# A change to a kernel

A Trainium2 kernel in raw Bass. Each change is traced through the code before it is run; then its result is given, and at the end why.

## The inputs

From the reference program:

~~~python
D_MODEL = 1024
BATCH = 1
SEQ = 256
DEPTH = 2
D_MIX = D_MODEL
HEAD_DIM = 64
N_Q_HEADS = 8
N_KV_HEADS = 2
GQA_GROUP = N_Q_HEADS // N_KV_HEADS
D_ATTN = N_Q_HEADS * HEAD_DIM
D_KV = N_KV_HEADS * HEAD_DIM
WINDOW = 128
ATT_BLOCK = 128
N_BUCKETS = 32
MAX_DISTANCE = 128
D_CONV = D_MIX // 4
CONV_WIDTH = 3
D_SGU = D_MIX // 4
SGU_GROUPS = 4
SGU_GROUP_DIM = D_SGU // SGU_GROUPS
SGU_CHUNK = 128
IN_SPLITS = (D_ATTN, D_KV, D_KV, D_CONV, D_CONV, D_CONV, D_SGU, D_SGU)
D_IN = D_ATTN + 2 * D_KV + 3 * D_CONV + 2 * D_SGU
PEER_HEADS = 8
PEER_TOPK = 16
N_KEYS = 128
N_EXPERTS = N_KEYS * N_KEYS
PEER_QDIM = 256
PEER_HALF = PEER_QDIM // 2
PEER_TOKEN_BLOCK = 128
EPS = 1e-6
NEG_INF = -1e30
CHUNK = 64
N_MIXERS = 2
N_GLA_LAYERS = (DEPTH + 1) // 2
N_LRU_LAYERS = DEPTH // 2
GLA_HEADS = 4
GLA_DK = D_MODEL // 2 // GLA_HEADS
GLA_DV = D_MODEL // GLA_HEADS
GLA_QK = GLA_HEADS * GLA_DK
GLA_VD = GLA_HEADS * GLA_DV
GLA_GATE_RANK = 16
GLA_GATE_TAU = 16.0
LRU_WIDTH = D_MODEL
def setup_inputs(seed=0):
    out = dict(first_inputs(seed))
    for name, value in second_inputs(seed + 1).items():
        if name != "x":
            out[name + "_2"] = value
    return out
def setup_inputs(seed=0):
    import zlib
    import numpy as np
    out = dict(_drawn_inputs(seed))
    spreads = {}
    factors = {'norm2_g': 3.172,
     'q_norm_g': 4.447,
     'k_norm_g': 3.824,
     'attn_sink': 12.035,
     'sgu_b': 13.806,
     'lru_b_r_2': 30.224,
     'lru_b_i_2': 8.0,
     'gla_b_gate_2': 3.655,
     'gla_norm_g_2': 3.745}
    for name, (base, spread) in spreads.items():
        noise = np.random.default_rng([zlib.crc32(name.encode()), seed]).standard_normal(out[name].shape)
        drawn = base * np.exp(spread * noise) if base else spread * noise
        out[name] = __import__('jax').numpy.asarray(drawn.astype(out[name].dtype))
    for name, factor in factors.items():
        out[name] = (out[name] * factor).astype(out[name].dtype)
    return out
~~~

## The kernel

This version passes the check below. Parts that the changes do not touch are left out, as marked.

~~~python
from contextlib import ExitStack
import numpy as np
import concourse.bass as bass
from concourse import mybir
P = 128
D = 1024
KT = D // P
T = 256
TB = T // P
DEPTH = 2
LAYERS = 2 * DEPTH
EPS = 1e-6
# ... lines 13 to 21 left out
BUCKETS, MAX_DIST = 32, 128
PH, TOPK, NKEYS = 8, 16, 128
EXPERTS, FE = 16, 512
GH, GDK, GDV, CHUNK, GRANK = 4, 128, 256, 64, 16
CONV2 = 4
SLOT = 16 * P
RING = 2
BANKS = 4
ADA_RING = 7
ADA_FIRST = KT
ADA_EXTRA_AT = 4096
ADA_PARTS = 3
ADA_SLOTS = ADA_PARTS * KT
EXP_SLOTS = 6
CAP = 64
LANE = 32
OVER = 12
PAIRS = EXPERTS // 2
TILES = PAIRS + OVER * LANE // P
PLACES = TILES * P
OWN = EXPERTS * EXP_SLOTS
EXTRA = OVER * EXP_SLOTS
LOADS = OWN + EXTRA
NS = 14
# ... lines 46 to 51 stand in the diff
        nonlocal s, u
        slot[name], unit[name] = s, u
        s += slots
        u += units
    for l in range(LAYERS):
# ... lines 57 to 93 left out
        if l < DEPTH:
            stage(("spare", l), 0, 1 if u % BANKS == 1 else 0)
            stage(("pq", l), 8, 2 * PH + 2)
            stage(("h1", l), 0, 2)
            stage(("picked", l), 0, 2 * TB)
        else:
# ... lines 100 to 106 stand in the diff
SLOT_OF, UNIT_OF = plan()
def pieces(l):
    return ((l, 1), (l, 2)) + (((l + 1, 0),) if l + 1 < LAYERS else ())
def before_of(l):
    return KT + ADA_SLOTS * l
# ... lines 112 to 121 left out
COLS = {}
# ... lines 123 to 136 left out
ROOM = 24576
# ... lines 138 to 141 left out
SLOT_AT = tuple(("wide", 2048 * i) for i in range(7)) + tuple(("arena", 2048 * i) for i in range(7))
ROWS = (TOP, TOP, TOP + 4096, TOP + 6144)
L1 = dict(bias=0, sgw=2048, qk=2560, v=3840, suv=4096, cb=5120, cc=5632, z=6144, yc=6660, kT=7172,
          vn=7428, lg=12288, pp=14336, pT=16384, qT=19456, ya=20480, ys=21504, sq2=22016, sq3=22528,
          rc=23552, tmp=23808)
FIRST_CONST = 2560
GLA_CONST = 512 + 256 + 512 + 128
# ... lines 149 to 162 stand in the diff
    return [tuple(OWN + 4 * EXP_SLOTS * (p - PAIRS) + 4 * s + j for j in range(4)) for s in range(EXP_SLOTS)]
def x_count(i):
    return sum(4 if n % 2 else 6 if n <= 2 * DEPTH else 8 for n in range(1, i + 1))
def pair_count(i, s):
    if i % 2:
        return x_count(i - 1) + s + 1
    return x_count(i - 1) + (2 * s + 2 if i > 2 * DEPTH else (2, 3, 5, 6)[s])
def uses_before(l, i):
    m = (l - DEPTH) * LOADS + i
    return m // NE
def landings_to(l, i, extra):
    at = ((l - DEPTH) * LOADS + i) % NE
    return sum(1 for n in range((l - DEPTH) * LOADS + i + 1) if n % NE == at and (n % LOADS >= OWN) == extra)
def program(nc, x, w, experts, ada, small, first_const, gla_const, keys, rows, out):
    with ExitStack() as ctx:
        def sb(name, shape, dt=F32):
            return ctx.enter_context(nc.sbuf_tensor(name, shape, dt))
        def sem(name):
            return ctx.enter_context(nc.semaphore(name))
        ring = sb("ring", [P, RING, SLOT])
# ... lines 183 to 189 stand in the diff
        cact = sb("cact", [P, 2, KT])
        rstd = sb("rstd", [P, T])
        ident = sb("ident", [P, P])
        iota = sb("iota", [P, TOPK])
        count = sb("count", [P, OVER * LANE])
        before = sb("before", [P, P])
        zeros = sb("zeros", [P, 512], BF16)
        extra_of = sb("extra_of", [P, 2 * OVER], U32)
        ones = sb("ones", [P, P])
        one = sb("one", [P, 1])
        eps = sb("eps", [P, 1])
        st = sb("st", [P, 6, 32])
        tv = sb("tv", [P, 16, TOPK])
        ti = sb("ti", [P, 16, TOPK], U32)
        tf = sb("tf", [P, 16, TOPK])
        bv = sb("bv", [P, TOPK])
        bp = sb("bp", [P, 3, TOPK], U32)
# ... lines 207 to 209 left out
        gate = sb("gate", [P, HB, TOPK])
        gate_sum = sb("gate_sum", [P, HB])
        dots = sb("dots", [P, PICKS])
        wgt = sb("wgt", [P, 2, GROUP])
        psr = sb("psr", [P, 16])
        sel = tf[:, :, :].rearrange("p (r a) k -> p r (a k)", a=2)
        seli = ti[:, 0:2, 0:8]
        later = sb("later", [P, P])
        chunk_of = sb("chunk_of", [P, 2])
        units = ctx.enter_context(nc.psum_tensor("units", [P, BANKS * 512], F32))
        accs = ctx.enter_context(nc.psum_tensor("accs", [P, 4 * 512], F32))
        unit = [units[:, 512 * i:512 * (i + 1)] for i in range(BANKS)]
        acc = [accs[:, 512 * i:512 * (i + 1)] for i in range(4)]
        slot_landed = [sem(f"slot_landed{i}") for i in range(RING)]
        slot_read = [sem(f"slot_read{i}") for i in range(RING)]
        first_landed = [sem(f"first_landed{i}") for i in range(ADA_FIRST)]
        ada_landed = [sem(f"ada_landed{i}") for i in range(ADA_RING)]
        ada_read, ada_row = sem("ada_read"), sem("ada_row")
        exp_landed = [sem(f"exp_landed{i}") for i in range(NE)]
        extra_landed = [sem(f"extra_landed{i}") for i in range(NE)]
# ... lines 230 to 235 stand in the diff
        x_landed, cols_landed, const_landed = sem("x_landed"), sem("cols_landed"), sem("const_landed")
        consts_made = sem("consts_made")
        c_ready = sem("c_ready")
        x_ready, sq_ready, hx_ready, h_ready = (
            sem("x_ready"), sem("sq_ready"), sem("hx_ready"), sem("h_ready"))
        acc_full, o_full = sem("acc_full"), sem("o_full")
        bias_masked = sem("bias_masked")
        qk_var, qk_std, qk_ready = sem("qk_var"), sem("qk_std"), sem("qk_ready")
        yc_ready, yc_sq, yc_std = sem("yc_ready"), sem("yc_sq"), sem("yc_std")
        vn_var, vn_std, vn_ready = sem("vn_var"), sem("vn_std"), sem("vn_ready")
        lg_ready, exp_done = sem("lg_ready"), sem("exp_done")
        ys_var, ys_std, ys_ready = sem("ys_var"), sem("ys_std"), sem("ys_ready")
        ya_var, ya_std, ya_ready = sem("ya_var"), sem("ya_std"), sem("ya_ready")
        m_ready = sem("m_ready")
        best_ready, gate_exp, gate_ready, idx_ready = (
            sem("best_ready"), sem("gate_exp"), sem("gate_ready"), sem("idx_ready"))
        row_landed = [sem(f"row_landed{i}") for i in range(NS)]
        dot_done, diag_ready, row_done = sem("dot_done"), sem("diag_ready"), sem("row_done")
        half_done = sem("half_done")
        keys_landed, h0_full, picked_read = sem("keys_landed"), sem("h0_full"), sem("picked_read")
        z_ready, soft_done, la_ready, kd_ready = (
            sem("z_ready"), sem("soft_done"), sem("la_ready"), sem("kd_ready"))
        o_var, o_std, o_ready = sem("o_var"), sem("o_std"), sem("o_ready")
        xc_ready, lam_abs, lam_exp, lam_ready = sem("xc_ready"), sem("lam_abs"), sem("lam_exp"), sem("lam_ready")
        tanh_done, m_sq, m_root = sem("tanh_done"), sem("m_sq"), sem("m_root")
        stored = sem("stored")
        def room(at, *shape):
            n = int(np.prod(shape))
            v = arena[:, at:at + n]
            if len(shape) == 2:
                v = v.rearrange("p (a b) -> p a b", b=shape[1])
# ... lines 267 to 272 stand in the diff
            at, n = COLS[name]
            return cols[:, at:at + n] if i is None else cols[:, at + i:at + i + 1]
        mT = room(MT, KT, T)
        sq = room(SQ, KT, T)
        hT = room(H, KT, T)
        S = room(TOP, TB, 2 * PH, P)
        queries = room(QT, 4, 512)
        diag = room(DIAG, 2 * GROUP, P)
        class Steps:
            def __init__(self, eng, s):
                self.eng, self.sem, self.n, self.base = eng, s, 0, 0
            def __call__(self, ins):
                self.n += 1
                ins.then_inc(self.sem, 1)
            def sync(self, back=0):
                self.eng.wait_ge(self.sem, self.base + (self.n - back))
# ... lines 289 to 296 left out
        def wait_full(eng, u, it=None, per=0):
            eng.wait_ge(unit_full[u % BANKS], upto(u // BANKS + 1, it, per // BANKS))
        def wait_taken(eng, u, it=None, per=0):
            eng.wait_ge(unit_taken[u % BANKS], upto(u // BANKS + 1, it, per // BANKS))
        def bank(u):
            return unit[u % BANKS]
        def wait_slot(eng, n):
            eng.wait_ge(slot_landed[n % RING], 16 * (n // RING + 1))
        def ada_piece(i):
            if i == ADA_FIRST - 1:
                return arena[:, ADA_EXTRA_AT:ADA_EXTRA_AT + SLOT]
            at = (i if i < ADA_FIRST else i - ADA_FIRST) % ADA_RING * SLOT
# ... lines 309 to 311 left out
        def row_slot(i):
            where, at = SLOT_AT[i % NS]
            return (wide if where == "wide" else arena)[:, at:at + 2 * D]
        def exp_slot(l, i):
            where, at = EXP_AT[((l - DEPTH) * LOADS + i) % NE]
# ... lines 317 to 321 left out
        def _(sp):
# ... lines 323 to 360 left out
        def _(pool):
            g = nc.gpsimd
            steps = Steps(pool, pool_step)
            def ada_loads(first, end):
                for i in range(first, end):
                    pool.wait_ge(ada_read, i - (ADA_RING if i >= ADA_FIRST + ADA_RING else ADA_FIRST) + 1)
                    pool.dma_start(ada_piece(i), ada[i]).then_inc(
                        ada_landed[(i - ADA_FIRST) % ADA_RING], 16)
# ... lines 369 to 374 stand in the diff
                    if uses_before(l, i):
                        pool.wait_ge(exp_read[at], uses_before(l, i))
                    p, (s, half) = i // (2 * EXP_SLOTS), divmod(i % (2 * EXP_SLOTS), 2)
                    pool.dma_start(exp_slot(l, i), experts[l - DEPTH, 2 * p + half, s]).then_inc(exp_landed[at], 16)
# ... lines 379 to 387 left out
            steps(g.memset(ident[:, :], 0.0))
            steps(g.memset(before[:, :], 1.0 / D))
            steps(g.memset(zeros[:, :], 0.0))
            steps(g.iota(count[:, :], pattern=[[1, OVER * LANE]], base=1, channel_multiplier=0,
# ... lines 392 to 412 left out
            g.memset(one[:, :], 1.0).then_inc(consts_made, 1)
            pool.wait_ge(consts_made, 1)
# ... lines 415 to 426 left out
            pool.dma_start(arena[:, 0:FIRST_CONST], first_const[0]).then_inc(const_landed, 16)
# ... lines 428 to 431 left out
            for l in range(LAYERS):
                if l:
                    pool.wait_ge(x_ready, x_count(2 * l))
                if 0 < l < DEPTH:
                    pool.dma_start(arena[:, 0:FIRST_CONST], first_const[l]).then_inc(const_landed, 16)
                    pool.dma_start(keys_sb[:, :, :], keys[l]).then_inc(keys_landed, 16)
                elif l == DEPTH:
                    pool.dma_start(arena[:, 0:GLA_CONST], gla_const).then_inc(const_landed, 16)
# ... lines 440 to 450 left out
        def _(pe):
            mm = nc.tensor.matmul
            def open_bank(u, it=None, per=0):
                if u >= BANKS:
                    wait_taken(pe, u - BANKS, it, per)
# ... lines 456 to 486 left out
            def transposes(u, srcs):
                open_bank(u)
                for i, a in enumerate(srcs):
                    ins = nc.tensor.transpose(bank(u)[:, i * P:(i + 1) * P], a, ident[:, :])
                ins.then_inc(unit_full[u % BANKS], 1)
            def norm(i):
# ... lines 493 to 500 left out
                ins.then_inc(unit_full[u % BANKS], 1)
            def ada_slots(n):
                for i in range(ada_at[0], ada_at[0] + n):
                    l, part, k = i // ADA_SLOTS, i % ADA_SLOTS // KT, i % KT
# ... lines 505 to 509 left out
                    for g in range(4):
                        ins = mm(ada_bank(l, part)[32 * g:32 * g + 32, :],
                                 cact[:, l // DEPTH, k:k + 1].broadcast_to([P, 32]),
                                 ada_piece(i)[:, g * 512:(g + 1) * 512], start=k == 0, stop=k == KT - 1,
                                 skip_group_check=True)
# ... lines 515 to 517 left out
            def mod_cols(u, at, which):
                l, part = which[-1]
                pe.wait_ge(ada_row, ADA_PARTS * l + part + 1)
# ... lines 521 to 526 left out
                ins.then_inc(unit_full[u % BANKS], 1)
# ... lines 528 to 533 left out
            def first_mixer(l):
# ... lines 535 to 556 left out
                for b in range(TB):
# ... lines 558 to 560 left out
                    for c in range(HEADS // per):
# ... lines 562 to 566 left out
                        ins.then_inc(unit_full[u % BANKS], 1)
# ... lines 568 to 575 left out
                ins.then_inc(unit_full[u % BANKS], 1)
# ... lines 577 to 585 left out
                ins.then_inc(unit_full[u % BANKS], 1)
# ... lines 587 to 597 left out
                for b in range(TB):
# ... lines 599 to 606 left out
                    ins.then_inc(unit_full[u % BANKS], 1)
# ... lines 608 to 624 left out
            def scores_of(l, h, blocks=range(TB)):
# ... lines 626 to 635 left out
                ins.then_inc(unit_full[u % BANKS], 1)
            def weigh(l, n, g):
# ... lines 638 to 640 left out
                first, size = groups(n)[g]
                for k in range(first, first + size):
                    i = TOPK * n + k
                    last = n % PH == PH - 1 and k == TOPK - 1
# ... lines 645 to 685 left out
            def gla(l):
# ... lines 687 to 694 left out
                ins.then_inc(unit_full[u % BANKS], 1)
# ... lines 696 to 698 left out
                for b in range(TB):
                    open_bank(u + b)
                    mm(bank(u + b)[:, :], alr[:, b * P:(b + 1) * P],
                       arena[0:GRANK, L2["wgu"]:L2["wgu"] + 512], start=True, stop=True).then_inc(
# ... lines 703 to 712 left out
                for b in range(TB):
                    open_bank(u + b)
                    mm(bank(u + b)[:, :], later[:, :], la[:, b, :], start=True, stop=True).then_inc(
# ... lines 716 to 722 left out
                ins.then_inc(unit_full[u % BANKS], 1)
# ... lines 724 to 727 left out
                def kvs(c):
                    b, r = c // 2, CHUNK * (c % 2)
                    for a in range(2):
# ... lines 731 to 735 left out
                        ins.then_inc(unit_full[(u + 2 * c + a) % BANKS], 1)
# ... lines 737 to 757 left out
            def lru(l):
                for name in ("lru_g", "lru_x"):
                    for s in range(4):
                        first = name == "lru_g" and s == 0
# ... lines 762 to 766 left out
                for name in ("lru_r", "lru_i"):
                    n, u = SLOT_OF[name, l], UNIT_OF[name, l]
                    wait_slot(pe, n)
                    for blk in range(4):
# ... lines 771 to 777 left out
                        ins.then_inc(unit_full[(u + blk) % BANKS], 1)
                ada_slots(2 * KT - 2)
            def moe(l):
                u = UNIT_OF["router", l]
                at, _ = COLS["rw"]
                open_bank(u)
                for b in range(TB):
                    for k in range(KT):
                        if b == 0:
                            pe.wait_ge(h_ready, KT * (2 * l + 1) + k + 1)
                        ins = mm(bank(u)[:, b * 16:(b + 1) * 16], hT[:, k, b * P:(b + 1) * P],
                                 cols[:, at + 16 * k:at + 16 * (k + 1)], start=k == 0, stop=k == KT - 1)
                ins.then_inc(unit_full[u % BANKS], 1)
                u = UNIT_OF["tokens", l]
# ... lines 792 to 796 left out
                u = UNIT_OF["rank", l]
                open_bank(u)
                for first, (o, b) in (((before, 0), (0, 0)), ((ones, 0), (16, 0)), ((before, 1), (16, 1)),
                                      ((ones, 0), (32, 0)), ((ones, 1), (32, 1))):
                    a, half = first
# ... lines 802 to 824 stand in the diff
                        pe.wait_ge(sems[exp_at(l, i)], 16 * landings_to(l, i, i >= OWN))
                held = []
                def release(ins):
                    if held:
                        ins.then_inc(exp_read[exp_at(l, held.pop())], 1)
                def lanes_mm(o, act, loads, c, start, stop, last):
                    n = P // len(loads)
                    for j, i in enumerate(loads):
                        ins = mm(o[j * n:(j + 1) * n, :], act[:, j * n:(j + 1) * n],
                                 exp_slot(l, i)[:, c * 512:(c + 1) * 512], start=start, stop=stop,
                                 skip_group_check=True)
                        if c == j == 0:
                            release(ins)
                        if last and j < len(loads) - 1:
                            ins.then_inc(exp_read[exp_at(l, i)], 1)
                    if last and not stop:
                        ins.then_inc(exp_read[exp_at(l, loads[-1])], 1)
                    elif last:
                        held.append(loads[-1])
# ... lines 844 to 858 stand in the diff
                    q, loads = tile_units(l, p), tile_loads(p)
                    wait_taken(pe, q["turn"])
                    for c, u in enumerate(q["down"]):
                        open_bank(u)
                        wait_loads(loads[4 + c])
                        for k in range(4):
                            ins = lanes_mm(bank(u), aT[:, k, :], loads[4 + c], k, k == 0, k == 3, k == 3)
# ... lines 866 to 884 stand in the diff
                    q = tile_units(l, p)
                    hidden(p)
                    if p:
# ... lines 888 to 900 stand in the diff
            pe.wait_ge(cols_landed, 16)
            for l in range(LAYERS):
                norm(2 * l)
                if l == 0:
# ... lines 905 to 913 left out
        def _(act):
            steps = Steps(act, act_step)
            af = nc.scalar.activation
            def take(u, o, i, func=ACT.Copy, it=None, per=0, **kw):
                wait_full(act, u, it, per)
                af(o, i, func, **kw).then_inc(unit_taken[u % BANKS], 1)
            def norm(i):
                if i == 0:
                    act.wait_ge(consts_made, 1)
# ... lines 923 to 926 left out
                for s in range(4):
# ... lines 928 to 934 left out
                    af(sq[:, k, :], xT[:, k, :], ACT.Square).then_inc(sq_ready, 1)
                u = UNIT_OF["norm", i]
                take(u, rstd[:, :], bank(u)[:, 0:T], ACT.Sqrt, bias=eps[:, :])
            def shift(i):
                for k in range(KT):
                    act.wait_ge(hx_ready, KT * i + k + 1)
                    sh = (i % 2) * 24 + k
                    af(hT[:, k, :], hT[:, k, :], ACT.Identity, bias=mods_of[:, i // 2 % 2, sh:sh + 1]).then_inc(
                        h_ready, 1)
            def take_rows(at, which):
                for i, (l, part) in enumerate(which):
                    act.wait_ge(ada_read, ADA_SLOTS * l + KT * (part + 1))
                    af(arena[:, at + i * 512:at + (i + 1) * 512], ada_bank(l, part)[:, :],
                       ACT.Copy).then_inc(ada_row, 1)
            def first_mixer(l):
# ... lines 950 to 966 left out
                af(st[:, 0, 0:20], st[:, 0, 0:20], ACT.Sqrt, bias=eps[:, :], scale=1.0 / HD).then_inc(qk_std, 1)
                act.wait_ge(vn_var, l + 1)
                af(st[:, 2, 0:8], st[:, 2, 0:8], ACT.Sqrt, bias=eps[:, :], scale=1.0 / 64).then_inc(vn_std, 1)
                act.wait_ge(yc_ready, l + 1)
                af(room(L1["sq2"], 512), room(L1["yc"], 512), ACT.Square).then_inc(yc_sq, 1)
                pp, pT = room(L1["pp"], HEADS, T), room(L1["pT"], 24, P)
                for b in range(TB):
# ... lines 974 to 981 left out
                    af(st[:, 5, 8 * b:8 * b + 8], st[:, 5, 8 * b:8 * b + 8], ACT.Exp).then_inc(exp_done, 1)
# ... lines 983 to 987 left out
                af(room(L1["rc"], T), room(L1["rc"], T), ACT.Sqrt).then_inc(yc_std, 1)
                act.wait_ge(ys_var, l + 1)
                af(st[:, 1, 20:22], st[:, 1, 20:22], ACT.Sqrt, bias=eps[:, :], scale=1.0 / 256).then_inc(ys_std, 1)
                act.wait_ge(ya_var, l + 1)
                af(st[:, 1, 24:26], st[:, 1, 24:26], ACT.Sqrt, bias=eps[:, :], scale=1.0 / 512).then_inc(ya_std, 1)
                take_rows(ROWS[l], pieces(l))
            def peer(l):
# ... lines 995 to 1010 left out
                def gate_of(n):
                    act.wait_ge(best_ready, HB * l + n + 1)
                    af(gate[:, n, :], gate[:, n, :], ACT.Exp, accum_out=gate_sum[:, n:n + 1]).then_inc(gate_exp, 1)
                def weights(n, g):
                    first, size = groups(n)[g]
# ... lines 1016 to 1033 left out
                def take_picked(b):
                    o = accs[:, 0:2 * 512] if b else accs[:, 2 * 512:4 * 512]
                    for c in range(2):
# ... lines 1037 to 1040 left out
                        af(room(TOP + b * D + 512 * c, 512), o[:, c * 512:(c + 1) * 512], ACT.Copy).then_inc(
# ... lines 1042 to 1066 left out
            def gla(l):
# ... lines 1068 to 1078 left out
                af(e, e, ACT.Ln, bias=1.0).then_inc(soft_done, 1)
# ... lines 1080 to 1095 left out
                af(st[:, 0, 0:8], st[:, 0, 0:8], ACT.Sqrt, bias=eps[:, :], scale=1.0 / GDV).then_inc(o_std, 1)
            def lru(l):
                gate = room(L3["gate"], KT, T)
                act.wait_ge(lam_abs, 1)
                af(st[:, 0, 0:8], st[:, 0, 8:16], ACT.Exp, scale=-1.0).then_inc(lam_exp, 1)
# ... lines 1101 to 1108 left out
                for name, o, bias in (("lru_r", "r", "lbr"), ("lru_i", "i", "lbi")):
                    ov = room(L3[o], KT, T)
                    for blk in range(4):
# ... lines 1112 to 1114 left out
                        take(u, ov[:, 2 * blk + 1, :], bank(u)[:, T:2 * T], ACT.Sigmoid, bias=col(bias, 2 * blk + 1))
# ... lines 1116 to 1120 left out
                for k in range(KT):
                    steps(af(t[:, k, :], r[:, k, :], ACT.Tanh, scale=st[:, 1, k:k + 1]))
                for k in range(KT):
                    ins = af(a[:, k, :], r[:, k, :], ACT.Exp, scale=st[:, 1, k:k + 1])
                    if k < KT - 1:
                        steps(ins)
                ins.then_inc(tanh_done, 1)
                act.wait_ge(m_sq, 1)
                af(room(L3["m"], 2048), room(L3["m"], 2048), ACT.Sqrt).then_inc(m_root, 1)
                take_rows(ROWS[l], pieces(l))
            def moe(l):
# ... lines 1132 to 1155 stand in the diff
                norm(2 * l)
                if l == 0:
                    take_rows(ROWS[0], ((0, 0),))
                shift(2 * l)
                (first_mixer if l < DEPTH else gla if l == DEPTH else lru)(l)
# ... lines 1161 to 1165 left out
        def _(dve):
            v = nc.vector
            steps = Steps(dve, dve_step)
            ts, tt, stt = v.tensor_scalar, v.tensor_tensor, v.scalar_tensor_tensor
            def took(ins, u):
                ins.then_inc(unit_taken[u % BANKS], 1)
# ... lines 1172 to 1176 left out
            def take_mods(u, which):
                wait_full(dve, u)
                for i, (l, part) in enumerate(which):
                    at = COLS["b_ada", l][0] + 16 * part
# ... lines 1181 to 1195 left out
            def norm(i):
# ... lines 1197 to 1203 left out
                for k in range(KT):
                    g = gain[:, k:k + 1] if i < 2 * LAYERS else col("final_g", k)
                    stt(hT[:, k, :], xT[:, k, :], g, rstd[:, :], ALU.mult, ALU.mult).then_inc(
# ... lines 1207 to 1225 left out
            def first_mixer(l):
# ... lines 1227 to 1262 left out
                tt(q3, q3, spread(rs, 2, [P, 20, HD]), ALU.mult).then_inc(qk_ready, 1)
# ... lines 1264 to 1266 left out
                tt(vn3, vn3, spread(st[:, 2, 0:8], 2, [P, 8, 64]), ALU.mult).then_inc(vn_ready, 1)
# ... lines 1268 to 1298 left out
                for b in range(TB):
# ... lines 1300 to 1316 left out
                    ts(st[:, 3, 8 * b:8 * b + 8], top, -1.0, None, ALU.mult).then_inc(lg_ready, 1)
# ... lines 1318 to 1365 left out
                tt(ys, ys, spread(st[:, 1, 20:22], 2, [P, TB, 256]), ALU.mult).then_inc(ys_ready, 1)
# ... lines 1367 to 1369 left out
                tt(ya, ya, spread(st[:, 1, 24:26], 2, [P, TB, 512]), ALU.mult).then_inc(ya_ready, 1)
# ... lines 1371 to 1386 left out
            def best(l, n):
                b, h = divmod(n, PH)
                s = [S[:, b, 2 * h + j, :] for j in range(2)]
                top, at = [tv[:, j, :] for j in range(2)], [ti[:, j, :] for j in range(2)]
# ... lines 1391 to 1421 left out
                ts(gate[:, n, :], bv[:, :], bv[:, 0:1], None, ALU.subtract).then_inc(best_ready, 1)
# ... lines 1423 to 1438 left out
                stt(idx[:, n, :], pick[:, 0, :], float(NKEYS), pick[:, 1, :], ALU.mult, ALU.add).then_inc(
                    idx_ready, 1)
            def gate_of(l, n):
# ... lines 1442 to 1444 left out
                ts(gate[:, n, :], gate[:, n, :], gate_sum[:, n:n + 1], None, ALU.mult).then_inc(gate_ready, 1)
            def dots_of(l, n, first, end):
# ... lines 1447 to 1454 left out
                at = u % BANKS * 512
# ... lines 1456 to 1499 left out
            def gla(l):
# ... lines 1501 to 1508 left out
                stt(e, zz, -1.0, zz, ALU.mult, ALU.max).then_inc(z_ready, 1)
# ... lines 1510 to 1512 left out
                tt(zz, zz, e, ALU.subtract).then_inc(la_ready, 1)
# ... lines 1514 to 1562 left out
                tt(o3, o3, spread(rs, 2, [P, 8, GDV]), ALU.mult).then_inc(o_ready, 1)
# ... lines 1564 to 1571 left out
            def lru(l):
                lam, s, s2, p = col("lam"), st[:, 2, 0:8], st[:, 2, 8:16], st[:, 2, 16:24]
                stt(st[:, 0, 8:16], lam, -1.0, lam, ALU.mult, ALU.max).then_inc(lam_abs, 1)
# ... lines 1575 to 1597 left out
                ts(st[:, 1, 0:8], p, -8.0, None, ALU.mult).then_inc(lam_ready, 1)
# ... lines 1599 to 1614 left out
                b_, hs = room(L3["b"], KT, T), room(L3["hs"], KT, T)
# ... lines 1616 to 1624 left out
                ts(m, m, -1.0, 1e-34, ALU.mult, ALU.max).then_inc(m_sq, 1)
# ... lines 1626 to 1634 left out
                tt(mT, hs, room(L3["gate"], KT, T), ALU.mult).then_inc(m_ready, 1)
            def route(l):
# ... lines 1637 to 1701 left out
                comb = sel[:, 7, :]
                steps(tt(comb.rearrange("p (b e) -> p b e", b=TB), r2b,
                         spread(top[:, 20:22], 2, [P, TB, EXPERTS]), ALU.mult))
                return r3, comb
            def places_of(l, mask, comb):
                row = tv[:, :, :].rearrange("p (r a) k -> p r (a k)", a=2)
                flat = tv[:, :, :].rearrange("p r k -> p (r k)")
                free = gate[:, :, :].rearrange("p n k -> p (n k)")
                u = UNIT_OF["rank", l]
                wait_full(dve, u)
                took(ts(flat[:, 32:80], bank(u)[:, 0:48], float(D), None, ALU.mult), u)
                wait_taken(dve, u)
# ... lines 1714 to 1720 stand in the diff
                for b in range(TB):
                    tt(by_expert(to, b), count[:, 0:CAP].unsqueeze(1).broadcast_to(own),
# ... lines 1723 to 1729 stand in the diff
                        steps(ins)
                blocks, ends, base = row[:, 2, 16:32], row[:, 3, 0:16], row[:, 3, 16:32]
                steps(ts(row[:, 7, 0:6], iota[:, 0:6], float(LANE), float(CAP), ALU.mult, ALU.add))
                steps.sync()
                more = free[:, 0:96].rearrange("p (e j) -> p e j", j=6)
                steps(tt(more, spread(n, 2, [P, EXPERTS, 6]), spread(row[:, 7, 0:6], 1, [P, EXPERTS, 6]), ALU.is_gt))
# ... lines 1736 to 1743 left out
                steps(tt(table, spread(ends, 1, [P, OVER, EXPERTS]), spread(iota[:, 0:OVER], 2, [P, OVER, EXPERTS]),
                         ALU.is_le))
                steps(tt(base, ends, blocks, ALU.subtract))
# ... lines 1747 to 1750 left out
                ts(extra_of[:, OVER:2 * OVER], owner, float(EXPERTS), None, ALU.is_lt).then_inc(table_ready, 1)
                over, at = row[:, 4, :], row[:, 5, :]
# ... lines 1753 to 1758 left out
                steps(tt(two(at), two(row[:, 1, :]), spread(base, 1, both), ALU.add))
                steps.sync()
                steps(tt(at, at, over, ALU.mult))
                steps.sync()
                a1, a2, w1, w2 = (row[:, 6, 2 * i:2 * i + 2] for i in range(4))
                steps(v.tensor_reduce(a1, two(at), AX, ALU.max))
                steps(v.tensor_reduce(a2, two(at), AX, ALU.add))
                steps.sync()
                steps(tt(a2, a2, a1, ALU.subtract))
                steps.sync()
                for a, w_ in ((a1, w1), (a2, w2)):
                    hit = free[:, 0:32]
                    steps(tt(two(hit), two(at), spread(a, 2, both), ALU.is_equal))
                    steps.sync()
                    steps(tt(hit, hit, comb, ALU.mult))
                    steps.sync()
                    steps(v.tensor_reduce(w_, two(hit), AX, ALU.add))
# ... lines 1776 to 1789 stand in the diff
                        steps(ins)
            def moe(l):
                mask, comb = route(l)
# ... lines 1793 to 1807 stand in the diff
            dve.wait_ge(x_landed, 16)
            for l in range(LAYERS):
                norm(2 * l)
                (first_mixer if l < DEPTH else gla if l == DEPTH else lru)(l)
                if l != DEPTH:
# ... lines 1813 to 1817 left out
def _t5_buckets():
    d = np.arange(P)
    exact = BUCKETS // 2
    ratio = np.log(np.maximum(d, 1).astype(np.float32) / np.float32(exact)) / np.float32(
        np.log(MAX_DIST / exact))
    large = np.minimum(exact + (ratio * np.float32(BUCKETS - exact)).astype(np.int32), BUCKETS - 1)
# ... lines 1824 to 1873 left out
def _small(i):
    t = np.zeros((P, NCOLS), np.float32)
    def put(name, a):
        at, n = COLS[name]
# ... lines 1878 to 1883 left out
    for l in range(LAYERS):
        first, m = l < DEPTH, l % DEPTH
# ... lines 1886 to 1918 left out
def kernel(**inputs):
# ... lines 1920 to 1935 left out
    args = [nc.dram_tensor(k, a.shape, F32, kind="ExternalInput").ap() for k, a in arrays.items()]
    args[-DEPTH:] = [args[-DEPTH:]]
    args.append(nc.dram_tensor("out_t", (D, T), F32, kind="ExternalOutput").ap())
# ... lines 1939 to 1941 left out
~~~

## The check

Each version is built for the chip and then run in the instruction-level simulator with its race detector on. The run must end, and the outputs must be finite and agree with the reference within bounds. A version can fail by a data race, a semaphore race, a deadlock, NaN or inf, wrong values, a read of memory that it has not written, or a refusal by the build. The simulator fills memory that was never written with NaN and refuses most reads of bytes that still belong to an earlier tile. The race detector takes semaphore waits and drains, with what follows from them, as order. Queue order serves between TensorE's matmuls and transposes, except in the row-tile case below; on another engine it does not order a compute instruction's write after an earlier compute instruction's read, whatever the distance. It also counts as data races, when nothing orders them, two engines on one PSUM bank and 32-partition quadrant, reads included; two matmuls from different row tiles of one tiling mode into one bank and quadrant; and two Pool instructions in which different Q7 cores both read or both write the same 16 partitions, the cores being counted from each operand's start partition. A wait on an engine's compute instruction covers its earlier compute instructions. Most reads of SBUF or PSUM bytes last written under another tensor's name are refused, padding included.

## Change 1, to the kernel above

~~~diff
--- before.py
+++ after.py
@@ -46,6 +46,26 @@
 HB = PH * TB
 GROUP = 4
 PICKS = HB * TOPK
+BATCHES = (TILES + 1) // 2
+def _tile_plan():
+    n = 0
+    at = [{} for _ in range(TILES)]
+    batch = []
+    def take(k):
+        nonlocal n
+        n += k
+        return tuple(range(n - k, n))
+    batch.append(take(4))
+    at[0]["back"], = take(1)
+    for p in range(TILES):
+        (at[p]["gate"],), (at[p]["up"],), (at[p]["turn"],) = take(1), take(1), take(1)
+        if p % 2 and p + 1 < TILES:
+            batch.append(take(4))
+        if p + 1 < TILES:
+            at[p + 1]["back"], = take(1)
+        at[p]["down"] = take(2)
+    return at, batch, n
+TILE_AT, BATCH_AT, TILE_UNITS = _tile_plan()
 def plan():
     slot, unit, s, u = {}, {}, 0, 0
     def stage(name, slots, units):
@@ -100,7 +120,7 @@
             stage(("router", l), 0, 1)
             stage(("tokens", l), 0, 2 * TB)
             stage(("rank", l), 0, 1)
-            stage(("tiles", l), 0, 8 * TILES)
+            stage(("tiles", l), 0, TILE_UNITS)
     stage(("norm", 2 * LAYERS), 0, 1)
     slot["end"] = s
     return slot, unit
@@ -149,14 +169,19 @@
 L2 = dict(bg=0, ng=512, wgu=768, wa=1280, qT=1408, k=2432, v=3456, gs=5504, alr=7552,
           lg=12288, e=13312, kd=14336, S=16384, o=18432, osq=20480, gam=22528, zz=22560)
 L3 = dict(gate=0, xp=2048, xc=4120, r=18432, i=12288, a=14336, t=16384, m=18432, b=12288, hs=20480)
-MOE = dict(to=8192, back=11008, tok=16384, hs=18432, si=19456, act=19968, aT=20480, bT=20992, o=21504)
+MOE = dict(to=8192, back=11008, tmp=13824, o_hi=14336, o_lo=15360, tok_hi=16384, tok_lo=18432, hs=20480,
+           si=22528, act=23040, aT=23552, bT=24064)
 EXP_AT = SLOT_AT[0:7] + SLOT_AT[7:11]
 NE = len(EXP_AT)
 def tile_units(l, p):
-    u = UNIT_OF["tiles", l] + 2 + 8 * p
-    last = p == TILES - 1
-    return dict(place=(u - 5, u - 4) if p else (u - 2, u - 1), gate=u, up=u + 1, turn=u + 2,
-                back=u + 3 if last else u + 5, down=(u + 4, u + 5) if last else (u + 6, u + 7))
+    u = UNIT_OF["tiles", l]
+    q = TILE_AT[p]
+    return dict(gate=u + q["gate"], up=u + q["up"], turn=u + q["turn"], back=u + q["back"],
+                down=tuple(u + d for d in q["down"]))
+def batch_units(l, q):
+    return tuple(UNIT_OF["tiles", l] + i for i in BATCH_AT[q])
+def batch_tiles(q):
+    return min(2 * q, TILES - 2)
 def tile_loads(p):
     if p < PAIRS:
         return [(2 * EXP_SLOTS * p + 2 * s, 2 * EXP_SLOTS * p + 2 * s + 1) for s in range(EXP_SLOTS)]
@@ -183,7 +208,10 @@
         wide = sb("wide", [P, WIDE])
         keys_sb = sb("keys_sb", [P, 2 * PH, P])
         xT = sb("xT", [P, KT, T])
-        arena = sb("arena", [P, ROOM])
+        with ExitStack() as brief:
+            arena = brief.enter_context(nc.sbuf_tensor("arena", [P, ROOM], F32))
+        arena_r = sb("arena_r", [P, ROOM], F32R)
+        ident_r = sb("ident_r", [P, P], F32R)
         cols = sb("cols", [P, NCOLS])
         mods_of = sb("mods_of", [P, 2, 48])
         gains_of = sb("gains_of", [P, 2, 2, KT])
@@ -230,6 +258,8 @@
         exp_read = [sem(f"exp_read{i}") for i in range(NE)]
         mask_ready, spread_ready, back_ready, extra_ready, table_ready = (
             sem("mask_ready"), sem("spread_ready"), sem("back_ready"), sem("extra_ready"), sem("table_ready"))
+        tok_hi_ready, tok_lo_ready, o_hi_ready, ident_ready = (
+            sem("tok_hi_ready"), sem("tok_lo_ready"), sem("o_hi_ready"), sem("ident_ready"))
         unit_full = [sem(f"unit_full{i}") for i in range(BANKS)]
         unit_taken = [sem(f"unit_taken{i}") for i in range(BANKS)]
         dve_step, act_step, pool_step = sem("dve_step"), sem("act_step"), sem("pool_step")
@@ -267,6 +297,10 @@
             elif len(shape) == 3:
                 v = v.rearrange("p (a b c) -> p a b c", b=shape[1], c=shape[2])
             return v
+        def exact(at, *shape):
+            n = int(np.prod(shape))
+            v = arena_r[:, at:at + n]
+            return v.rearrange("p (a b) -> p a b", b=shape[1]) if len(shape) == 2 else v
         def spread(a, axis, shape):
             return a.unsqueeze(axis).broadcast_to(shape)
         def col(name, i=None):
@@ -369,6 +403,17 @@
             def expert_loads(l):
                 pool.wait_ge(ada_read, after_of(l))
                 for i in range(OWN):
+                    if i == NE:
+                        tok = room(MOE["hs"], TB, D)
+                        tok_hi, tok_lo = exact(MOE["tok_hi"], TB, D), exact(MOE["tok_lo"], TB, D)
+                        for n in range(2 * TB):
+                            b, c = divmod(n, 2)
+                            u = UNIT_OF["tokens", l] + n
+                            pool.wait_ge(tok_hi_ready, 2 * TB * (l - DEPTH) + n + 1)
+                            wait_taken(pool, u)
+                            cut = slice(c * 512, (c + 1) * 512)
+                            g.tensor_tensor(tok_lo[:, b, cut], tok[:, b, cut], tok_hi[:, b, cut].bitcast(F32),
+                                            ALU.subtract).then_inc(tok_lo_ready, 1)
                     at = exp_at(l, i)
                     if EXP_AT[at][0] == "arena" and i < NE:
                         pool.wait_ge(m_ready, l + 1)
@@ -802,23 +847,34 @@
                     ins = mm(bank(u)[:, o:o + 16], a[:, :], mask[:, half, :], start=half == 0, stop=half == 1 or o == 0,
                              skip_group_check=True)
                 ins.then_inc(unit_full[u % BANKS], 1)
-                to = room(MOE["to"], TB, PLACES)
+                to = exact(MOE["to"], TB, PLACES)
                 back = room(MOE["back"], TB, PLACES)
-                tok = room(MOE["tok"], TB, D)
-                hs = room(MOE["hs"], KT, P)
+                toks = exact(MOE["tok_hi"], TB, D), exact(MOE["tok_lo"], TB, D)
+                hs = room(MOE["hs"], KT, 2 * P)
                 aT = room(MOE["aT"], 4, P)
                 h = arena[:, MOE["act"]:MOE["act"] + 512]
-                bT = room(MOE["bT"], T)
-                o = room(MOE["o"], D)
-                def place(p):
-                    units_ = tile_units(l, p)["place"]
-                    for c, u in enumerate(units_):
+                os = exact(MOE["o_hi"], D), exact(MOE["o_lo"], D)
+                def place(q):
+                    at = batch_tiles(q) * P
+                    for c, u in enumerate(batch_units(l, q)):
                         open_bank(u)
-                        for k in range(4):
+                        for j in range(2):
+                            k = 2 * c + j
                             for b in range(TB):
-                                ins = mm(bank(u)[:, k * P:(k + 1) * P], tok[:, b, (4 * c + k) * P:(4 * c + k + 1) * P],
-                                         to[:, b, p * P:(p + 1) * P], start=b == 0, stop=b == TB - 1)
+                                for part, tok in enumerate(toks):
+                                    ins = mm(bank(u)[:, j * T:(j + 1) * T], tok[:, b, k * P:(k + 1) * P],
+                                             to[:, b, at:at + 2 * P], start=b + part == 0, stop=b + part == TB)
                         ins.then_inc(unit_full[u % BANKS], 1)
+                def turn_back(p):
+                    u = tile_units(l, p)["back"]
+                    open_bank(u)
+                    for b in range(TB):
+                        mm(bank(u)[:, b * P:(b + 1) * P], to[:, b, p * P:(p + 1) * P], ident_r[:, :],
+                           start=True, stop=True)
+                    for b in range(TB):
+                        ins = mm(bank(u)[:, T:T + 1], back[:, b, p * P:(p + 1) * P], one[:, :],
+                                 start=b == 0, stop=b == TB - 1)
+                    ins.then_inc(unit_full[u % BANKS], 1)
                 def wait_loads(loads):
                     for i in loads:
                         sems = exp_landed if i < OWN else extra_landed
@@ -844,15 +900,16 @@
                     return ins
                 def hidden(p):
                     q, loads = tile_units(l, p), tile_loads(p)
-                    for c in range(2):
-                        wait_taken(pe, q["place"][c])
+                    half = p % 2 * P
+                    for u in batch_units(l, p // 2):
+                        wait_taken(pe, u)
                     for name, first in (("gate", 0), ("up", 2)):
                         u = q[name]
                         open_bank(u)
                         for s in range(2):
                             wait_loads(loads[first + s])
                             for k in range(4):
-                                ins = lanes_mm(bank(u), hs[:, 4 * s + k, :], loads[first + s], k, s + k == 0,
+                                ins = lanes_mm(bank(u), hs[:, 4 * s + k, half:half + P], loads[first + s], k, s + k == 0,
                                                s == 1 and k == 3, k == 3)
                         ins.then_inc(unit_full[u % BANKS], 1)
                 def down(p):
@@ -866,19 +923,23 @@
                         ins.then_inc(unit_full[u % BANKS], 1)
                 def add(p):
                     q = tile_units(l, p)
+                    bT = exact(MOE["bT"] + p % 2 * T, T)
                     for u in (q["back"], *q["down"]):
                         wait_taken(pe, u)
                     for d in range(KT):
-                        ins = mm(acc[d // 2][:, (d % 2) * T:(d % 2 + 1) * T], o[:, d * P:(d + 1) * P], bT,
-                                 start=False, stop=p == TILES - 1, skip_group_check=True)
-                        if d == 0:
-                            release(ins)
+                        for part, o in enumerate(os):
+                            ins = mm(acc[d // 2][:, (d % 2) * T:(d % 2 + 1) * T], o[:, d * P:(d + 1) * P], bT,
+                                     start=False, stop=p == TILES - 1 and part == 1, skip_group_check=True)
+                            if d + part == 0:
+                                release(ins)
                     if p == TILES - 1:
                         ins.then_inc(acc_full, 1)
-                for i in range(2 * TB):
-                    wait_taken(pe, UNIT_OF["tokens", l] + i)
+                pe.wait_ge(tok_lo_ready, 2 * TB * (l - DEPTH + 1))
                 pe.wait_ge(spread_ready, TB * (l - DEPTH + 1))
                 place(0)
+                pe.wait_ge(back_ready, l - DEPTH + 1)
+                pe.wait_ge(ident_ready, 1)
+                turn_back(0)
                 for b in range(4):
                     mm(acc[b][:, :], zeros[:, 0:P], zeros[:, :], start=True, stop=False, skip_group_check=True)
                 for p in range(TILES):
@@ -888,13 +949,12 @@
                         add(p - 1)
                     wait_taken(pe, q["up"])
                     transposes(q["turn"], [h[:, i * P:(i + 1) * P] for i in range(4)])
+                    if p + 1 == PAIRS:
+                        pe.wait_ge(extra_ready, l - DEPTH + 1)
+                    if p % 2 and p + 1 < TILES:
+                        place((p + 1) // 2)
                     if p + 1 < TILES:
-                        if p + 1 == PAIRS:
-                            pe.wait_ge(extra_ready, l - DEPTH + 1)
-                        place(p + 1)
-                    if p == 0:
-                        pe.wait_ge(back_ready, l - DEPTH + 1)
-                    transposes(q["back"], [back[:, b, p * P:(p + 1) * P] for b in range(TB)])
+                        turn_back(p + 1)
                     down(p)
                 add(TILES - 1)
             pe.wait_ge(consts_made, 1)
@@ -1132,24 +1192,42 @@
                 act.wait_ge(h_ready, KT * (2 * l + 2))
                 u = UNIT_OF["router", l]
                 take(u, sel[:, 0, :], bank(u)[:, 0:32], ACT.Sigmoid)
-                tok, hs, aT = room(MOE["tok"], TB, D), room(MOE["hs"], KT, P), room(MOE["aT"], 4, P)
+                tok_hi, hs, aT = exact(MOE["tok_hi"], TB, D), room(MOE["hs"], KT, 2 * P), room(MOE["aT"], 4, P)
                 si = arena[:, MOE["si"]:MOE["si"] + 512]
-                bT = room(MOE["bT"], T)
+                o_hi = exact(MOE["o_hi"], D)
                 for b in range(TB):
                     for c in range(2):
                         u = UNIT_OF["tokens", l] + 2 * b + c
-                        take(u, tok[:, b, c * 512:(c + 1) * 512], bank(u)[:, :])
-                def take_places(p):
-                    for c, u in enumerate(tile_units(l, p)["place"]):
-                        take(u, hs[:, 4 * c:4 * c + 4, :], bank(u)[:, :].rearrange("p (a b) -> p a b", b=P))
+                        wait_full(act, u)
+                        af(tok_hi[:, b, c * 512:(c + 1) * 512], bank(u)[:, :], ACT.Copy).then_inc(tok_hi_ready, 1)
+                        take(u, room(MOE["hs"], TB, D)[:, b, c * 512:(c + 1) * 512], bank(u)[:, :])
+                def take_places(q):
+                    for c, u in enumerate(batch_units(l, q)):
+                        o, i = hs[:, 2 * c:2 * c + 2, :], bank(u)[:, :].rearrange("p (a b) -> p a b", b=T)
+                        if batch_tiles(q) < 2 * q:
+                            o, i = o[:, :, 0:P], i[:, :, P:T]
+                        take(u, o, i)
+                def take_back(p):
+                    u = tile_units(l, p)["back"]
+                    wait_full(act, u)
+                    steps(af(wgt[:, p % 2, 0:1], bank(u)[:, T:T + 1], ACT.Copy))
+                    steps.sync()
+                    take(u, exact(MOE["bT"] + p % 2 * T, T), bank(u)[:, 0:T])
                 take_places(0)
+                take_back(0)
                 for p in range(TILES):
                     q = tile_units(l, p)
                     take(q["gate"], si, bank(q["gate"])[:, :], ACT.Silu)
                     take(q["turn"], aT, bank(q["turn"])[:, :].rearrange("p (a b) -> p a b", b=P))
+                    if p % 2 and p + 1 < TILES:
+                        take_places((p + 1) // 2)
                     if p + 1 < TILES:
-                        take_places(p + 1)
-                    take(q["back"], bT, bank(q["back"])[:, 0:T])
+                        take_back(p + 1)
+                    for c, u in enumerate(q["down"]):
+                        wait_full(act, u)
+                        af(o_hi[:, c * 512:(c + 1) * 512], bank(u)[:, :], ACT.Copy).then_inc(o_hi_ready, 1)
+            act.wait_ge(consts_made, 1)
+            af(ident_r[:, :], ident[:, :], ACT.Copy).then_inc(ident_ready, 1)
             act.wait_ge(cols_landed, 16)
             af(cact[:, :, :], cols[:, 0:16].rearrange("p (a b) -> p a b", b=KT), ACT.Silu).then_inc(c_ready, 1)
             for l in range(LAYERS):
@@ -1714,7 +1792,7 @@
                 place, n = row[:, 0, :], row[:, 2, 0:16]
                 steps(stt(place, row[:, 1, :], 1.0, mask, ALU.add, ALU.mult))
                 steps.sync()
-                to, back = room(MOE["to"], TB, PLACES), room(MOE["back"], TB, PLACES)
+                to, back = exact(MOE["to"], TB, PLACES), room(MOE["back"], TB, PLACES)
                 own = [P, EXPERTS, CAP]
                 def by_expert(a, b):
                     return a[:, b, 0:EXPERTS * CAP].rearrange("p (e r) -> p e r", r=CAP)
@@ -1723,7 +1801,7 @@
                        spread(place[:, 16 * b:16 * b + 16], 2, own), ALU.is_equal).then_inc(spread_ready, 1)
                 dve.wait_ge(spread_ready, TB * (l - DEPTH + 1))
                 for b in range(TB):
-                    ins = tt(by_expert(back, b), by_expert(to, b), spread(comb[:, 16 * b:16 * b + 16], 2, own), ALU.mult)
+                    ins = tt(by_expert(back, b), by_expert(to, b).bitcast(F32), spread(comb[:, 16 * b:16 * b + 16], 2, own), ALU.mult)
                     if b:
                         ins.then_inc(back_ready, 1)
                     else:
@@ -1776,14 +1854,16 @@
                     steps.sync()
                 for b in range(TB):
                     t_, k_ = to[:, b, EXPERTS * CAP:PLACES], back[:, b, EXPERTS * CAP:PLACES]
-                    steps(ts(t_, count[:, :], a1[:, b:b + 1], w1[:, b:b + 1], ALU.is_equal, ALU.mult))
+                    tmp = room(MOE["tmp"], OVER * LANE)
+                    steps.sync()
+                    steps(ts(tmp, count[:, :], a1[:, b:b + 1], w1[:, b:b + 1], ALU.is_equal, ALU.mult))
                     steps(ts(k_, count[:, :], a2[:, b:b + 1], w2[:, b:b + 1], ALU.is_equal, ALU.mult))
                     steps.sync()
-                    steps(tt(k_, k_, t_, ALU.add))
+                    steps(tt(k_, k_, tmp, ALU.add))
                     steps.sync()
-                    steps(ts(t_, count[:, :], a1[:, b:b + 1], None, ALU.is_equal))
+                    steps(ts(tmp, count[:, :], a1[:, b:b + 1], None, ALU.is_equal))
                     steps.sync()
-                    ins = stt(t_, count[:, :], a2[:, b:b + 1], t_, ALU.is_equal, ALU.add)
+                    ins = stt(t_, count[:, :], a2[:, b:b + 1], tmp, ALU.is_equal, ALU.add)
                     if b:
                         ins.then_inc(extra_ready, 1)
                     else:
@@ -1793,15 +1873,18 @@
                 places_of(l, mask, comb)
                 si = arena[:, MOE["si"]:MOE["si"] + 512]
                 h = arena[:, MOE["act"]:MOE["act"] + 512]
-                o = room(MOE["o"], D)
+                o_hi, o_lo = exact(MOE["o_hi"], D), exact(MOE["o_lo"], D)
                 for p in range(TILES):
                     q = tile_units(l, p)
+                    wait_taken(dve, q["back"])
                     wait_taken(dve, q["gate"])
                     wait_full(dve, q["up"])
-                    took(tt(h, si, bank(q["up"])[:, :], ALU.mult), q["up"])
+                    took(stt(h, si, wgt[:, p % 2, 0:1], bank(q["up"])[:, :], ALU.mult, ALU.mult), q["up"])
                     for c, u in enumerate(q["down"]):
+                        dve.wait_ge(o_hi_ready, 2 * (TILES * (l - DEPTH) + p) + c + 1)
                         wait_full(dve, u)
-                        took(v.tensor_copy(o[:, c * 512:(c + 1) * 512], bank(u)[:, :]), u)
+                        cut = slice(c * 512, (c + 1) * 512)
+                        took(tt(o_lo[:, cut], bank(u)[:, :], o_hi[:, cut].bitcast(F32), ALU.subtract), u)
                 acc_residual(l)
             dve.wait_ge(consts_made, 1)
             dve.wait_ge(cols_landed, 16)
~~~

### Trace

1. The hunks in order:
- `_tile_plan` gives per-tile unit numbers and batches. `plan` reserves `TILE_UNITS` instead of `8 * TILES`.
- The MOE map moves; `tile_units`, `batch_units` and `batch_tiles` change.
- `arena_r` (F32R) is allocated after `arena` is released, plus `ident_r`.
- Four semaphores and the helper `exact` are added.
- Pool computes `tok_lo` inside `expert_loads`.
- PE places two tiles per batch, `turn_back` replaces the back transposes, and `add` uses hi/lo.
- ACT makes `tok_hi`, a plain copy, `wgt`, `bT`, `o_hi` and `ident_r`.
- DVE writes `to` as F32R, uses `tmp`, scales h by `wgt` and makes `o_lo`.

2. Plan numbers. TILES = 8 + 12*32/128 = 11. Batch 0 takes units 0-3 and back0 takes 4. Tile 0: gate 5, up 6, turn 7, back1 8, down 9, 10. Tile 1: gate 11, up 12, turn 13, batch1 14-17, back2 18, down 19, 20. Odd p = 1, 3, 5, 7, 9 append five batches, so there are six in all. Total: 24 + 11 + 33 + 22 = 90. The PE order (hidden, add, turn, place, turn_back, down) is the numbering order.

3. The old stage was 88 units, a multiple of four, so layer 3 now shifts by two banks. Could a user need alignment? Printed lru code indexes `(u + blk) % BANKS`, one bank each. The two-bank `"spare"` alignment is for `l < DEPTH`, before this stage. Some other unit uses of layer 3 are left out.

4. Memory map in words: to 8192-11008 (2*1408), back to 13824, tmp 13824-14208, o_hi 14336-15360, o_lo to 16384, tok_hi to 18432, tok_lo to 20480, hs to 22528 (8*256), si to 23040, act to 23552, aT to 24064, bT two by 256 to 24576 = ROOM. Expert slots use arena 0-8192. There is no overlap.

5. Names. `arena_r` has the shape and size of the just-released `arena`, so it takes the same bytes. Is any byte written under one name and read under the other? `to` is written by `exact` and read by PE as `exact` and by DVE as `by_expert(to, b).bitcast(F32)`, the same tensor. tok_hi, tok_lo, o_hi, o_lo and bT are all `exact` on both sides. back, tmp, hs, si, act and aT are `room`/`arena` on both sides. The old read of `t_` as input is replaced by `tmp`. Layer 3 rewrites its L3 regions by `take`, `af` and DVE before reading them; xp and xc lie below 8192, where only `arena` writes.

6. Every byte of `to`: columns 0:1024 for both b by the `is_equal` loop, 1024:1408 by the final `stt`. place(0) to place(3) read columns below 1024. Batch 4 is placed at p=7, after `if p + 1 == PAIRS: pe.wait_ge(extra_ready, ...)`. turn_back(8) follows the same wait. Batch 5 reads 1152:1408, since batch_tiles(5) = min(10, 9) = 9.

7. The last batch. ACT copies `i[:, :, P:T]` (tile 10) into `o[:, :, 0:P]`, and hidden(10) uses half = 0. It matches.

8. Token split. ACT increments tok_hi_ready, then copies the bank into hs and increments taken. Pool waits for both, then writes tok_lo. PE waits for `tok_lo_ready` >= 4, later 8, four increments per layer. This wait replaces the removed waits on the token units and covers tok_hi through Pool's waits. take_places(0) overwrites hs only after place(0) is full, which follows Pool's reads. Pool operands are all SBUF.

9. Does Pool block at `i == NE`? Loads 0-10 are issued first. Tokens and `take` need no expert data, so Pool goes on. In layer 3 loads 0-10 wait for exp_read uses of layer 2, which end with the release in add(10).

10. Bank turns. place(1) at p=1 opens 14 (needs 10, DVE down of tile 0), 15 (gate 11), 16 (up 12), 17 (turn 13). ACT takes turn 13 before `take_places(1)`. back2 (18) needs 14 taken; down 19 and 20 need 15 and 16. hidden(2) opens 21 and 22 after 17 and 18. ACT's order gate, turn, places, back, down follows this. DVE for tile p needs back(p), taken by ACT one tile earlier. The start: turn_back(0) opens 4 after 0 is taken; ACT's take_places(0) does not wait for back. No cycle results.

11. Reuse of buffers. hs for batch 1 is written after place(1) is full, and PE ran hidden(1) before that. bT[(p+1)%2] was read by add(p-1); take_back(p+1) waits for turn_back(p+1), issued after add(p-1) on PE, whose matmuls complete in order. wgt[(p+1)%2] was read by DVE at p-1; PE waited for up(p-1) before its later full increments. o_hi and o_lo of tile p wait for down(p) full, after add(p-1). si and h of p+1 wait for gate and up of p+1, after `wait_taken(pe, q["up"])` and turn(p). Each overwrite has an edge.

12. Could ACT and DVE collide in PSUM on the down banks? DVE waits for `o_hi_ready` >= 2*(11*(l-2)+p)+c+1, the count after ACT's read of that same bank. While DVE reads bank c=0, ACT reads another bank. Tokens, places and back are read by ACT alone.

13. `turn_back` flags: the column-256 group starts after both selection groups are closed. Its b=1 matmul has start False, and no other start comes between, so the sum stands. In `place`, start holds only for (0,0) and stop only for b+part = 2, which is (1,1); the j=0 group closes before j=1 starts. In `add`, `start=False` accumulates on the zeros matmul.

14. Values. `back` summed over tokens gives one weight per place, in partitions equal to h's rows. Selection by bT (0/1) then adds weight*down, the same product as before. A place holds one token; count begins at 1, so at = 0 selects nothing. hi plus lo restores the value that F32R rounding drops. The Trainium skill gives no mantissa width for float32r.

15. The extra loop: `steps.sync()` opens each b, so tmp of b=1 follows the `stt` of b=0 through `steps(ins)`. k_ reads tmp after a sync; the rewrite of tmp follows another. extra_ready on b=1 covers earlier DVE work.

16. `ident_r` is written after `consts_made` >= 1, and PE waits for ident_ready. Growth is 512 bytes per partition; the full total cannot be formed because `WIDE` and `NCOLS` are not printed. `F32R` is assigned in no printed line. DVE's `stt` has one PSUM tensor input. Matmul pairs in F32R are F32R on both sides; back with `one` is F32 on both.

17. Weighing: no certain fault is found. The riskiest new access is the alias `arena_r` over `arena`, closed by each region keeping one name from write to read. Next is the hs region used first as the token copy, closed by `pe.wait_ge(tok_lo_ready, ...)`. The residual risk is a builder rule on F32R or space. The forecast is a pass.

Verdict before the run: it passes the check (chance of passing: 77 in 100).

### Result

The version passed the check. It also gave the right result on a Trainium2 chip.

## Why change 1 passed

A near version failed with a data race:

~~~text
RaceCondition: Single-core race (core 0)
WRITE(arena) without proper synchronization with prior op READ(arena) which is DVE instruction #2261, but this WRITE is only synchronized with DVE instructions through #2260.
[cut]
~~~

From that version to this one:

~~~diff
--- before.py
+++ after.py
@@ -1856,4 +1856,5 @@
                     t_, k_ = to[:, b, EXPERTS * CAP:PLACES], back[:, b, EXPERTS * CAP:PLACES]
                     tmp = room(MOE["tmp"], OVER * LANE)
+                    steps.sync()
                     steps(ts(tmp, count[:, :], a1[:, b:b + 1], w1[:, b:b + 1], ALU.is_equal, ALU.mult))
                     steps(ts(k_, count[:, :], a2[:, b:b + 1], w2[:, b:b + 1], ALU.is_equal, ALU.mult))
~~~

The weakest place is the scratch `tmp`, one stretch of `arena` that both trips of `for b in range(TB)` share. Trip 0 ends with `ins = stt(t_, count[:, :], a2[:, b:b + 1], tmp, ALU.is_equal, ALU.add)`, which reads it. Trip 1 begins with `steps(ts(tmp, count[:, :], a1[:, b:b + 1], w1[:, b:b + 1], ...))`, which overwrites it.

The added `steps.sync()` before that `ts` waits for every counted DVE step, and trip 0's `stt` is counted by `steps(ins)`. That orders the write after the read.

The near version lacks only this line. Its last wait before trip 1's write stood before the `stt`. The message says the same: the write is synchronized only through #2260, while the read is #2261. The message does not name the lines; #2261 is likely trip 0's `stt`, and #2260 the `ts` that refills `tmp`.

The deciding rule comes from the check: queue order on DVE does not order a write after an earlier read. The earlier kernel needed no such wait, because its intermediate was `t_`, a different slice of `to` for each `b`. Whether the near version would go wrong on a chip is not run; the Trainium skill's VectorE page measures stale same-engine reads after writes, not this write after a read.

The trace in hindsight. The forecast was right. Step 15 decided it: it named `tmp` of b=1, the `stt` of b=0, `steps(ins)` and the opening `steps.sync()`, exactly the pair the near version's race points to. Step 17 ranked the `arena_r` alias as the riskiest access instead, though the near run broke at `tmp`. The pass settles the doubts of step 16 about space and F32R for this build, and step 5's name-by-name reading held. Step 14's "hi plus lo restores the value" rested on an unprinted F32R width; the pass shows only agreement within the bounds. Step 3 left other unit uses of the last layer unread, and the result closes that doubt.

To carry over. When a loop's intermediate moves from a slice per trip to one shared scratch, check that a wait covering the last read of one trip stands before the first write of the next, even when both run on VectorE.
